# A change to a kernel

A Trainium2 kernel in Tile. Each change is traced through the code before it is run; then its result is given, and at the end why.

## The inputs

From the reference program:

~~~python
D_MODEL = 1024
BATCH = 1
SEQ = 256
DEPTH = 1
GRID_W = 64
CTX_LEN = 256
HEAD_DIM = 64
KV_HEADS = 2
A_HEADS = 8
B_HEADS = 8
GROUP = A_HEADS // KV_HEADS
Q_BLOCK = 128
WINDOW = 128
BAND = Q_BLOCK + 2 * WINDOW
ROPE_HALF = HEAD_DIM // 2
ROPE_THETA = 10000.0
N_EXPERTS = 32
TOP_K = 4
D_EXPERT = D_MODEL
SWIGLU_ALPHA = 1.702
SWIGLU_LIMIT = 7.0
RMS_EPS = 1e-6
ATTN_SCALE = HEAD_DIM ** -0.5
NEG_INF = -1e30
KV_W = KV_HEADS * HEAD_DIM
Q_A = A_HEADS * HEAD_DIM
Q_B = B_HEADS * HEAD_DIM
KV_COLS = 4 * KV_W
IN_COLS = KV_COLS + Q_A + Q_B + 2 * D_MODEL
kernel_name = 'hybrid_gated_gqa_window_moe_dit_block'
_drawn_inputs = setup_inputs
def setup_inputs(seed: int = 0) -> dict:
    key = jax.random.key(seed)
    ks = jax.random.split(key, 22)
    L, D = DEPTH, D_MODEL
    def nrm(k, shape, scale):
        return jax.random.normal(k, shape, jnp.float32) * scale
    return {
        'x': nrm(ks[0], (BATCH, SEQ, D), 1.0),
        'c': nrm(ks[1], (BATCH, D), 1.0),
        'ctx': nrm(ks[2], (BATCH, CTX_LEN, D), 1.0),
        'c_ctx': nrm(ks[3], (D,), 1.0),
        'w_mod': nrm(ks[4], (L, D, 6 * D), 0.5 * D ** -0.5),
        'b_mod': nrm(ks[5], (L, 6 * D), 0.01),
        'norm1_g': 1.0 + nrm(ks[6], (L, D), 0.02),
        'norm2_g': 1.0 + nrm(ks[7], (L, D), 0.02),
        'w_in': nrm(ks[8], (L, D, IN_COLS), D ** -0.5),
        'q_norm_g': 1.0 + nrm(ks[9], (L, HEAD_DIM), 0.02),
        'k_norm_g': 1.0 + nrm(ks[10], (L, HEAD_DIM), 0.02),
        'sink': nrm(ks[11], (L, B_HEADS), 0.5),
        'w_br_a': nrm(ks[12], (L, Q_A, D), Q_A ** -0.5),
        'w_br_b': nrm(ks[13], (L, Q_B, D), Q_B ** -0.5),
        'w_o': nrm(ks[14], (L, D, D), D ** -0.5),
        'w_router': nrm(ks[15], (L, D, N_EXPERTS), D ** -0.5),
        'b_router': nrm(ks[16], (L, N_EXPERTS), 0.01),
        'w_e1': nrm(ks[17], (L, N_EXPERTS, D, 2 * D_EXPERT), D ** -0.5),
        'b_e1': nrm(ks[18], (L, N_EXPERTS, 2 * D_EXPERT), 0.01),
        'w_e2': nrm(ks[19], (L, N_EXPERTS, D_EXPERT, D), D_EXPERT ** -0.5),
        'b_e2': nrm(ks[20], (L, N_EXPERTS, D), 0.01),
        'final_g': 1.0 + nrm(ks[21], (D,), 0.02),
    }
def setup_inputs(seed=0):
    import zlib
    import numpy as np
    out = dict(_drawn_inputs(seed))
    spreads = {}
    factors = {'ctx': 2.775,
     'b_mod': 3.109,
     'norm1_g': 8.0,
     'norm2_g': 3.688,
     'q_norm_g': 8.0,
     'k_norm_g': 8.0,
     'sink': 8.0,
     'b_router': 4.85,
     'b_e1': 23.485,
     'b_e2': 64.0,
     'final_g': 7.346}
    for name, (base, spread) in spreads.items():
        noise = np.random.default_rng([zlib.crc32(name.encode()), seed]).standard_normal(out[name].shape)
        drawn = base * np.exp(spread * noise) if base else spread * noise
        out[name] = __import__('jax').numpy.asarray(drawn.astype(out[name].dtype))
    for name, factor in factors.items():
        out[name] = (out[name] * factor).astype(out[name].dtype)
    return out
~~~

## The kernel

This version passes the check below. Parts that the changes do not touch are left out, as marked.

~~~python
from contextlib import ExitStack
import concourse.bass as bass
import concourse.tile as tile
from concourse import mybir
from concourse._compat import with_exitstack
F32 = mybir.dt.float32
F32R = mybir.dt.float32r
BF16 = mybir.dt.bfloat16
I32 = mybir.dt.int32
AF = mybir.ActivationFunctionType
ALU = mybir.AluOpType
AX = mybir.AxisListType
PSUM = bass.MemoryType.PSUM
DRAM = bass.MemoryType.DRAM
NE = 32
CAP = 64
EPS = 1e-6
ALPHA = 1.702
LIMIT = 7.0
BIG = 1024.0
LOW = -3.0e38
N_RING_A = 6
N_RING_B = 8
C_ID, C_IOTA, C_BD, C_BD2, C_TRI, C_COS, C_SIN, C_MK, C_END = 0, 128, 192, 320, 322, 450, 706, 962, 1218
C_KEEP = 192
V_CC, V_N1G, V_N2G, V_QG, V_BM, V_END = 0, 16, 24, 32, 36, 84
@with_exitstack
def tile_dit_block(ctx: ExitStack, tc: tile.TileContext, xcT, consts, small, rows,
# ... lines 29 to 31 left out
    per = ctx.enter_context(tc.tile_pool(name="per", bufs=1))
    ring_a = ctx.enter_context(tc.tile_pool(name="ring_a", bufs=N_RING_A))
    dram = ctx.enter_context(tc.tile_pool(name="dram", bufs=1, space=DRAM))
    late = ExitStack()
    pieces = []
    for i in range(8):
        pieces.append(("mod0", i, w_mod[0, i]))
    for i in (2, 3, 0, 1, 4, 5):
        pieces.append(("in", i, w_in[i]))
    for u in range(8):
        pieces.append(("in", 6 + u, w_in[6 + u]))
# ... lines 43 to 49 left out
    for e in range(NE):
        for k in range(8):
            pieces.append(("w1", (e, k), w1[e, k]))
        for k in range(4):
            pieces.append(("w2", (e, k), w2[e, k]))
    state = {"next": 0, "a": N_RING_A, "b": 0, "ring_b": None}
    held = {}
    def pump():
        while state["next"] < len(pieces) and (state["a"] or state["b"]):
            kind, idx, src = pieces[state["next"]]
            which = "a" if state["a"] else "b"
            pool = ring_a if which == "a" else state["ring_b"]
            t = pool.tile([128, 2048], F32, name="ring_" + which, tag="ring_" + which)
            nc.sync.dma_start(out=t, in_=src)
            held[kind, idx] = (t, which)
            state[which] -= 1
            state["next"] += 1
    def take(kind, idx):
        return held[kind, idx][0]
    def done(kind, idx):
        state[held.pop((kind, idx))[1]] += 1
        pump()
    fr = ExitStack()
    f1 = fr.enter_context(tc.tile_pool(name="f1", bufs=1))
    ps1 = fr.enter_context(tc.tile_pool(name="ps1", bufs=1, space=PSUM))
    sm = per.tile([128, V_END], F32, name="sm")
    nc.scalar.dma_start(out=sm, in_=small)
    xn = []
    for i in range(2):
        t = f1.tile([128, 4, 512], F32, name="xn", tag="p", bufs=2)
        nc.sync.dma_start(out=t, in_=xcT[:, 4 * i:4 * i + 4, :])
        xn.append(t)
    keep = per.tile([128, C_KEEP], F32, name="keep")
    nc.scalar.dma_start(out=keep, in_=consts[:, 0:C_KEEP])
    cst = f1.tile([128, C_END - C_KEEP], F32, name="cst")
    nc.scalar.dma_start(out=cst, in_=consts[:, C_KEEP:C_END])
    pump()
    sinkb = f1.tile([128, 8], F32, name="sinkb")
    nc.scalar.dma_start(out=sinkb, in_=rows[0:1, 0:8].to_broadcast([128, 8]))
    bmr = f1.tile([128, 512], F32, name="bmr")
# ... lines 90 to 93 left out
    def const(c, n):
        return cst[:, c - C_KEEP:c - C_KEEP + n]
    ones = per.tile([128, 128], F32, name="ones")
    nc.vector.memset(ones, 1.0)
    ones_b = per.tile([128, 128], BF16, name="ones_b")
    nc.vector.memset(ones_b, 1.0)
    eps = per.tile([128, 1], F32, name="eps")
    nc.vector.memset(eps, EPS)
    tri = per.tile([128, 128], BF16, name="tri")
    id_b = f1.tile([128, 128], BF16, name="id_b")
    mk_b = f1.tile([128, 2, 128], BF16, name="mk_b")
    bd, bd2 = const(C_BD, 128), const(C_BD2, 2)
    cos, sin = const(C_COS, 256), const(C_SIN, 256)
    junk = per.tile([128, 1], F32, name="junk")
    cc = sm[:, V_CC:V_CC + 16].rearrange("p (k r) -> p k r", r=2)
    th = f1.tile([128, 8, 2], F32, name="th")
    nc.scalar.activation(out=th, in_=cc, func=AF.Tanh, scale=0.5)
    cmod = f1.tile([128, 8, 32], F32, name="cmod")
# ... lines 112 to 118 left out
    for nm, col in (("q", 0), ("k", 2)):
        tb = f1.tile([128, 2, 256], F32, name="rope_" + nm)
        nc.gpsimd.tensor_scalar(out=tb[:, 0, :], in0=cos, scalar1=sm[:, V_QG + col:V_QG + col + 1],
                                scalar2=None, op0=ALU.mult)
        nc.gpsimd.tensor_scalar(out=tb[:, 1, :], in0=sin, scalar1=sm[:, V_QG + col + 1:V_QG + col + 2],
                                scalar2=None, op0=ALU.mult)
        rope[nm] = (tb[:, 0, :], tb[:, 1, :])
    rope["b"] = (cos, sin)
    nsink = f1.tile([128, 8], F32, name="nsink")
    nc.vector.tensor_scalar(out=nsink, in0=sinkb, scalar1=-1.0, scalar2=None, op0=ALU.mult)
    ssp = ps1.tile([128, 512], F32, name="ssp", tag="y")
    for k in range(8):
        sq = f1.tile([128, 512], F32, name="sq", tag="t2", bufs=3)
        v = xn[k // 4][:, k % 4, :]
        if k % 2:
            nc.vector.tensor_tensor(out=sq, in0=v, in1=v, op=ALU.mult)
        else:
            nc.scalar.activation(out=sq, in_=v, func=AF.Square)
        nc.tensor.matmul(ssp, ones, sq, start=(k == 0), stop=(k == 7))
    rinv = f1.tile([128, 512], F32, name="rinv", tag="t2", bufs=3)
    nc.scalar.activation(out=rinv, in_=ssp, func=AF.Sqrt, bias=eps, scale=1.0 / 1024)
    nc.vector.reciprocal(rinv, rinv)
    for k in range(8):
        v = xn[k // 4][:, k % 4, :]
        (nc.gpsimd if k >= 6 else nc.vector).tensor_tensor(out=v, in0=v, in1=rinv, op=ALU.mult)
    mod_ps, modc = {}, {}
    def mod_step(g, k):
        if k == 0:
            mod_ps[g] = ps1.tile([128, 512], F32, name="mod", tag="mod")
        w = take(f"mod{g}", k)
        for j in range(4):
            nc.tensor.matmul(mod_ps[g][32 * j:32 * j + 32, :], cmod[:, k, :], w[:, 512 * j:512 * j + 512],
                             start=(k == 0), stop=(k == 7))
        done(f"mod{g}", k)
    def mod_turn(g, n_r):
        msb = f1.tile([128, 512], F32, name="msb", tag="t2", bufs=3)
        nc.vector.tensor_copy(msb, mod_ps[g])
        mtp = ps1.tile([128, 4, 128], F32, name="mtp", tag="tp")
        for b in range(4):
            nc.tensor.transpose(mtp[:, b, :], msb[:, 128 * b:128 * b + 128], ident)
        modc[g] = per.tile([128, n_r, 16], F32, name=f"modc{g}")
        bmv = sm[:, V_BM + 16 * g:V_BM + 16 * g + 16].rearrange("p (j b) -> p b j", j=4)
        mtv = mtp.rearrange("p b (j r) -> p b j r", j=4)
        for r in range(n_r):
            nc.vector.tensor_tensor(out=modc[g][:, r, :].rearrange("p (j b) -> p b j", j=4),
                                    in0=mtv[:, :, :, r], in1=bmv, op=ALU.add)
        return msb
    for k in range(8):
        mod_step(0, k)
    mod_turn(0, 2)
    mod0 = modc[0]
    a1 = f1.tile([128, 2, 8], F32, name="a1")
    for r in range(2):
        nc.vector.scalar_tensor_tensor(out=a1[:, r, :], in0=mod0[:, r, 8:16], scalar=1.0,
                                       in1=sm[:, V_N1G:V_N1G + 8], op0=ALU.add, op1=ALU.mult)
    h_hi = [f1.tile([128, 8, 256], F32R, name="hx_hi"), f1.tile([128, 8, 256], F32R, name="hc_hi", tag="hc", bufs=2)]
    h_lo = [f1.tile([128, 8, 256], F32R, name="hx_lo"), f1.tile([128, 8, 256], F32R, name="hc_lo", tag="hc", bufs=2)]
    def modulate(r):
        for k in range(8):
            v = xn[k // 4][:, k % 4, 256 * r:256 * r + 256]
            nc.scalar.activation(out=h_hi[r][:, k, :], in_=v, func=AF.Identity, bias=mod0[:, r, k:k + 1],
                                 scale=a1[:, r, k:k + 1])
            nc.vector.tensor_scalar(out=v, in0=v, scalar1=a1[:, r, k:k + 1], scalar2=mod0[:, r, k:k + 1],
                                    op0=ALU.mult, op1=ALU.add)
            nc.vector.tensor_tensor(out=h_lo[r][:, k, :], in0=v, in1=h_hi[r][:, k, :].bitcast(F32),
                                    op=ALU.subtract)
    n_split = [0]
    def split(pool, src):
        n = n_split[0]
        n_split[0] += 1
        hi = pool.tile([128, 1024], F32R, name="whi", bufs=2)
        lo = pool.tile([128, 1024], F32R, name="wlo", bufs=2)
        nc.scalar.copy(out=hi, in_=src)
        (nc.vector if n % 4 == 3 else nc.gpsimd).tensor_tensor(out=lo, in0=src, in1=hi.bitcast(F32),
                                                               op=ALU.subtract)
        return hi, lo
    def mm3(ps, lt, rt, start, stop):
        nc.tensor.matmul(ps, lt[0], rt[0], start=start, stop=False)
        nc.tensor.matmul(ps, lt[0], rt[1], start=False, stop=False)
        nc.tensor.matmul(ps, lt[1], rt[0], start=False, stop=stop)
    halves = []
    for i in (2, 3, 0, 1, 4, 5, 6, 7, 8, 9, 10, 11, 12, 13):
        halves += [(i, 0), (i, 1)]
    parts = {}
    def prep(n):
        if n < len(halves):
            i, b = halves[n]
            parts[i, b] = split(f1, take("in", i)[:, 1024 * b:1024 * b + 1024])
            if b:
                done("in", i)
    def proj(i, b, rs, ps=None):
        n = halves.index((i, b))
        prep(n + 1)
        w = [t.rearrange("p (k c) -> p k c", k=8) for t in parts.pop((i, b))]
        if ps is None:
            ps = ps1.tile([128, 512], F32, name="mm", tag="mm", bufs=2)
        for r in rs:
            for k in range(8):
                mm3(ps[:, 256 * r:256 * r + 256], [t[:, k, :] for t in w],
                    (h_hi[r][:, k, :], h_lo[r][:, k, :]), k == 0, k == 7)
        return ps
    shuf = [(i + 16) % 32 for i in range(32)]
    Q = f1.tile([128, 8, 2, 256], F32R, name="Q")
    K = f1.tile([128, 2, 2, 2, 512], F32R, name="K")
    vt = f1.tile([128, 4, 256], F32, name="vt")
    ssq = ps1.tile([128, 2, 8], F32, name="ssq", tag="y")
    LO, HI = slice(0, 64), slice(64, 128)
    def rotate(dst, src, nm):
        c, s = rope[nm]
        sh = f1.tile([128, 256], F32, name="sh", tag="t1", bufs=3)
        nc.vector.stream_shuffle(out=sh, in_=src, mask=shuf)
        nc.vector.tensor_tensor(out=dst, in0=src, in1=c, op=ALU.mult)
        nc.gpsimd.tensor_tensor(out=sh, in0=sh, in1=s, op=ALU.mult)
        nc.vector.tensor_tensor(out=dst, in0=dst, in1=sh, op=ALU.add)
    sq_pend = []
    def flush_sq():
        while sq_pend:
            c, sq = sq_pend.pop(0)
            for qt in range(2):
                nc.tensor.matmul(ssq[:, qt, 2 * c:2 * c + 2], sq[:, 128 * qt:128 * qt + 128], bd2,
                                 start=True, stop=True)
    def q_chunk(i, b):
        c = 2 * (i - 2) + b
        ps = proj(i, b, (0,))
        flush_sq()
        if c < 4:
            sq = f1.tile([128, 256], F32, name="sqq", tag="t1", bufs=3)
            nc.scalar.activation(out=sq, in_=ps[:, 0:256], func=AF.Square)
            sq_pend.append((c, sq))
        q = f1.tile([128, 256], F32, name="q", tag="t1", bufs=3)
        rotate(q, ps[:, 0:256], "q" if c < 4 else "b")
        nc.scalar.copy(out=Q[LO, c, 0, :], in_=q[LO])
        nc.scalar.copy(out=Q[HI, c, 1, :], in_=q[HI])
        nc.vector.tensor_tensor(out=Q[HI, c, 0, :], in0=q[LO], in1=Q[LO, c, 0, :].bitcast(F32), op=ALU.subtract)
        nc.vector.tensor_tensor(out=Q[LO, c, 1, :], in0=q[HI], in1=Q[HI, c, 1, :].bitcast(F32), op=ALU.subtract)
    def k_parts(br, k):
        for kv, own, other in ((0, LO, HI), (1, HI, LO)):
            nc.scalar.copy(out=K[own, br, kv, 0, :], in_=k[own])
            nc.vector.tensor_copy(K[other, br, kv, 0, :], k[own])
            nc.vector.tensor_tensor(out=K[own, br, kv, 1, :], in0=k[own],
                                    in1=K[own, br, kv, 0, :].bitcast(F32), op=ALU.subtract)
            nc.gpsimd.tensor_copy(K[other, br, kv, 1, :], K[own, br, kv, 1, :])
    prep(0)
    modulate(0)
    for i in (2, 3):
        for b in range(2):
            q_chunk(i, b)
            if i == 2 and b == 0:
                modulate(1)
    ka = proj(0, 0, (0, 1))
    flush_sq()
    sqk = f1.tile([128, 512], F32, name="sqk", tag="t2", bufs=3)
    nc.scalar.activation(out=sqk, in_=ka, func=AF.Square)
    kb = proj(0, 1, (0, 1))
    ssk = ps1.tile([128, 512], F32, name="ssk", tag="s", bufs=3)
    nc.tensor.matmul(ssk, bd, sqk, start=True, stop=True)
    rs = f1.tile([128, 2, 8], F32, name="rs")
    nc.scalar.activation(out=rs, in_=ssq, func=AF.Sqrt, bias=eps, scale=1.0 / 64)
    rk = f1.tile([128, 512], F32, name="rk", tag="t2", bufs=3)
    nc.scalar.activation(out=rk, in_=ssk, func=AF.Sqrt, bias=eps, scale=1.0 / 64)
    nc.vector.reciprocal(rs, rs)
    nrs = f1.tile([128, 2, 8], F32, name="nrs")
    nc.vector.tensor_scalar(out=nrs, in0=rs, scalar1=-0.125, scalar2=None, op0=ALU.mult)
    nc.vector.tensor_scalar(out=rs, in0=rs, scalar1=0.125, scalar2=None, op0=ALU.mult)
    nc.vector.reciprocal(rk, rk)
    kn = f1.tile([128, 512], F32, name="kn", tag="t2", bufs=3)
    nc.vector.tensor_tensor(out=kn, in0=ka, in1=rk, op=ALU.mult)
    kr = f1.tile([128, 512], F32, name="kr", tag="t2", bufs=3)
    rotate(kr[:, 0:256], kn[:, 0:256], "k")
    nc.vector.tensor_scalar(out=kr[:, 256:512], in0=kn[:, 256:512],
                            scalar1=sm[:, V_QG + 2:V_QG + 3], scalar2=None, op0=ALU.mult)
    k_parts(0, kr)
    kr = f1.tile([128, 512], F32, name="kr", tag="t2", bufs=3)
    rotate(kr[:, 0:256], kb[:, 0:256], "b")
    nc.scalar.copy(out=kr[:, 256:512], in_=kb[:, 256:512])
    k_parts(1, kr)
    vps = [ps1.tile([128, 512], F32, name="vps", tag="mm" if t % 2 else "s", bufs=2 if t % 2 else 3)
           for t in range(4)]
    for b in range(2):
        prep(halves.index((1, b)) + 1)
        w = [t.rearrange("p (k c) -> p k c", k=4) for t in parts.pop((1, b))]
        for t in range(4):
            r, o = t // 2, 128 * (t % 2)
            for kk in range(4):
                k = 4 * b + kk
                mm3(vps[t][:, 0:256], (h_hi[r][:, k, o:o + 128], h_lo[r][:, k, o:o + 128]),
                    (w[0][:, kk, :], w[1][:, kk, :]), k == 0, k == 7)
    for t in range(4):
        nc.scalar.copy(out=vt[:, t, :], in_=vps[t][:, 0:256])
    for i in (4, 5):
        for b in range(2):
            q_chunk(i, b)
    tanh = [per.tile([128, 4, 256], F32, name=f"tanh{i}", tag="t4", bufs=4) for i in range(4)]
    y_hi = per.tile([128, 8, 256], F32R, name="y_hi", tag="y8", bufs=2)
    y_lo = per.tile([128, 8, 256], F32R, name="y_lo", tag="y8", bufs=2)
    P_t, PT_t = {}, {}
    def scores(u, i):
        qt, kv = divmod(i, 2)
        br, c = divmod(u, 4)
        if i == 0:
            P_t[u] = f1.tile([128, 4, 512], F32, name="P", tag="p", bufs=2)
        ps = ps1.tile([128, 512], F32, name="s", tag="s", bufs=3)
        q = Q[:, u, kv, 128 * qt:128 * qt + 128]
        nc.tensor.matmul(ps, q, K[:, br, kv, 0, :], start=True, stop=False)
        nc.tensor.matmul(ps, q, K[:, br, kv, 1, :], start=False, stop=(br == 0))
        if br:
            o = 128 * (1 - qt)
            nc.tensor.matmul(ps[:, o:o + 128], id_b, mk_b[:, qt, :], start=False, stop=True)
        st = f1.tile([128, 4], F32, name="st", tag="st", bufs=8)
        nc.vector.reduce_max(st[:, 0:1], ps, axis=AX.X)
        p = P_t[u][:, i, :]
        if br == 0:
            col = 2 * c + kv
            nc.vector.tensor_tensor(out=st[:, 1:2], in0=st[:, 0:1], in1=nrs[:, qt, col:col + 1], op=ALU.mult)
            nc.scalar.activation(out=p, in_=ps, func=AF.Exp, bias=st[:, 1:2],
                                 scale=rs[:, qt, col:col + 1], accum_out=st[:, 2:3])
        else:
            h = 4 * kv + c
            nc.vector.tensor_scalar(out=st[:, 1:2], in0=st[:, 0:1], scalar1=-0.125,
                                    scalar2=nsink[:, h:h + 1], op0=ALU.mult, op1=ALU.min)
            nc.scalar.activation(out=p, in_=ps, func=AF.Exp, bias=st[:, 1:2], scale=0.125,
                                 accum_out=st[:, 2:3])
            nc.scalar.activation(out=st[:, 3:4], in_=sinkb[:, h:h + 1], func=AF.Exp, bias=st[:, 1:2])
            nc.vector.tensor_tensor(out=st[:, 2:3], in0=st[:, 2:3], in1=st[:, 3:4], op=ALU.add)
        nc.vector.reciprocal(st[:, 2:3], st[:, 2:3])
        nc.vector.tensor_scalar(out=p, in0=p, scalar1=st[:, 2:3], scalar2=None, op0=ALU.mult)
    def turn(u, i):
        qt, kv = divmod(i, 2)
        if i == 0:
            PT_t[u] = f1.tile([128, 2, 4, 256], F32, name="PT", tag="hc", bufs=2)
        p = P_t[u][:, i, :]
        tp = ps1.tile([128, 4, 128], F32, name="tp", tag="tp")
        for kc in range(4):
            nc.tensor.transpose(tp[:, kc, :], p[:, 128 * kc:128 * kc + 128], ident)
        dst = PT_t[u][:, kv, :, 128 * qt:128 * qt + 128]
        if i % 2:
            nc.vector.tensor_copy(dst, tp)
        else:
            nc.scalar.copy(out=dst, in_=tp)
    def weigh(u):
        br = u // 4
        y = ps1.tile([128, 256], F32, name="y", tag="y")
        for kc in range(4):
            for kv in range(2):
                nc.tensor.matmul(y[64 * kv:64 * kv + 64, :],
                                 vt[:, kc, 128 * br + 64 * kv:128 * br + 64 * kv + 64],
                                 PT_t[u][:, kv, kc, :], start=(kc == 0), stop=(kc == 3))
        nc.scalar.copy(out=y_hi[:, u, :], in_=y)
        nc.vector.tensor_tensor(out=y_lo[:, u, :], in0=y, in1=y_hi[:, u, :].bitcast(F32), op=ALU.subtract)
    def gate(u, b):
        m = 2 * u + b
        ps = proj(6 + u, b, (0,))
        nc.scalar.activation(out=tanh[m // 4][:, m % 4, :], in_=ps[:, 0:256], func=AF.Tanh, scale=0.5)
    g2_dram = dram.tile([1, 1024], F32, name="g2_dram")
    for i in range(4):
        scores(0, i)
    for u in range(8):
        for i in range(4):
            if u < 7 and i < 2:
                scores(u + 1, i)
            if i % 2 == 0:
                gate(u, i // 2)
            turn(u, i)
            if u < 7 and i >= 2:
                scores(u + 1, i)
        g = 1 + u // 4
        for j in range(2):
            mod_step(g, 2 * (u % 4) + j)
        if u % 4 == 3:
            msb = mod_turn(g, 1)
            if g == 2:
                nc.vector.tensor_tensor(out=msb[HI], in0=msb[HI], in1=bmr[HI], op=ALU.add)
                for j in range(2):
                    nc.gpsimd.dma_start(out=g2_dram[0:1, 512 * j:512 * j + 512],
                                        in_=msb[64 + 32 * j:65 + 32 * j, :])
        weigh(u)
    nc.scalar.activation(out=junk, in_=eps, func=AF.Sqrt)
    fr.close()
    ring_b = late.enter_context(tc.tile_pool(name="ring_b", bufs=N_RING_B))
    state["ring_b"], state["b"] = ring_b, N_RING_B
    moe = late.enter_context(tc.tile_pool(name="moe", bufs=1))
    mid = ExitStack()
    ps2 = mid.enter_context(tc.tile_pool(name="ps2", bufs=2, space=PSUM))
    x1T = moe.tile([128, 8, 256], F32, name="x1T", tag="x1")
    nc.scalar.dma_start(out=x1T, in_=xcT[:, :, 0:256])
    wr = moe.tile([128, 8, 32], F32, name="wr")
    nc.scalar.dma_start(out=wr, in_=w_r)
    brb = moe.tile([128, 32], F32, name="brb")
    nc.scalar.dma_start(out=brb, in_=rows[0:1, 32:64].to_broadcast([128, 32]))
    pump()
    g2 = moe.tile([128, 1024], F32, name="g2")
    nc.gpsimd.dma_start(out=g2, in_=g2_dram[0:1, :].to_broadcast([128, 1024]))
    be1 = moe.tile([128, 512], F32, name="be1")
    nc.scalar.dma_start(out=be1, in_=b1)
    g1h = moe.tile([128, 8], F32, name="g1h")
    nc.vector.tensor_scalar(out=g1h, in0=modc[1][:, 0, 0:8], scalar1=0.5, scalar2=None, op0=ALU.mult)
    sh2 = modc[1][:, 0, 8:16]
    a2 = moe.tile([128, 8], F32, name="a2")
    nc.vector.scalar_tensor_tensor(out=a2, in0=modc[2][:, 0, 0:8], scalar=1.0, in1=sm[:, V_N2G:V_N2G + 8],
                                   op0=ALU.add, op1=ALU.mult)
    m_hi = moe.tile([128, 8, 256], F32R, name="m_hi", tag="m8", bufs=2)
    m_lo = moe.tile([128, 8, 256], F32R, name="m_lo", tag="m8", bufs=2)
    halves2 = [("br", i, b) for i in range(4) for b in range(2)] + [("wo", i, b) for i in range(4) for b in range(2)]
    def prep2(n):
        if n < len(halves2):
            kind, i, b = halves2[n]
            parts[kind, i, b] = split(moe, take(kind, i)[:, 1024 * b:1024 * b + 1024])
            if b:
                done(kind, i)
    prep2(0)
    for i in range(4):
        t = []
        for br in range(2):
            prep2(2 * i + br + 1)
            w = [v.rearrange("p (k c) -> p k c", k=4) for v in parts.pop(("br", i, br))]
            for mm in range(2):
                m = 2 * i + mm
                ps = ps2.tile([128, 512], F32, name="br", tag="ab"[mm])
                for k in range(4):
                    mm3(ps[:, 0:256], [v[:, k, 128 * mm:128 * mm + 128] for v in w],
                        (y_hi[:, 4 * br + k, :], y_lo[:, 4 * br + k, :]), k == 0, k == 3)
                g = 8 * br + m
                d = moe.tile([128, 256], F32, name="mt", tag="mt", bufs=4)
                nc.vector.scalar_tensor_tensor(out=d, in0=tanh[g // 4][:, g % 4, :], scalar=1.0,
                                               in1=ps[:, 0:256], op0=ALU.add, op1=ALU.mult)
                t.append(d)
        for mm in range(2):
            m = 2 * i + mm
            nc.vector.tensor_tensor(out=t[mm], in0=t[mm], in1=t[2 + mm], op=ALU.add)
            nc.scalar.copy(out=m_hi[:, m, :], in_=t[mm])
            nc.vector.tensor_tensor(out=m_lo[:, m, :], in0=t[mm], in1=m_hi[:, m, :].bitcast(F32), op=ALU.subtract)
    z = per.tile([128, 2, 1024], F32, name="z", tag="y8", bufs=2)
    acc = per.tile([128, 2, 1024], F32, name="acc", tag="y8", bufs=2)
    rl = ps2.tile([128, 512], F32, name="rl", tag="rl", bufs=1)
    rt = moe.tile([128, 2], F32, name="rt")
    mask = moe.tile([128, 2, 32], F32, name="mask")
    mask_b = moe.tile([128, 2, 32], BF16, name="mask_b")
    comb = moe.tile([128, 2, 32], F32, name="comb")
    rankm = moe.tile([128, 2, 32], F32, name="rankm")
    lb = moe.tile([128, 32], F32, name="lb")
    def stats(m, zt, sq):
        tp = ps2.tile([128, 4, 128], F32, name="tz", tag="tp", bufs=2)
        for tb in range(2):
            s = slice(128 * tb, 128 * tb + 128)
            nc.tensor.matmul(rl[:, 64 + tb:65 + tb], sq[:, s], ones[:, 0:1], start=(m == 0 and tb == 0),
                             stop=(m == 7), skip_group_check=True)
            nc.tensor.matmul(rl[:, 32 * tb:32 * tb + 32], zt[:, s], wr[:, m, :], start=False, stop=(m == 7),
                             skip_group_check=True)
        for tb in range(2):
            nc.tensor.transpose(tp[:, tb, :], zt[:, 128 * tb:128 * tb + 128], ident)
        nc.scalar.copy(out=z[:, :, 128 * m:128 * m + 128], in_=tp[:, 0:2, :])
    pend = None
    for m in range(8):
# ... lines 472 to 474 left out
        ps = ps2.tile([128, 512], F32, name="o", tag="ab"[m % 2])
# ... lines 476 to 481 left out
        sq = moe.tile([128, 256], F32, name="sq2", tag="mt", bufs=4)
        nc.scalar.activation(out=sq, in_=x1T[:, m, :], func=AF.Square)
        zt = moe.tile([128, 256], F32, name="zt", tag="mt", bufs=4)
        nc.vector.tensor_scalar(out=zt, in0=x1T[:, m, :], scalar1=a2[:, m:m + 1], scalar2=None, op0=ALU.mult)
        pend = (m, zt, sq)
        if m == 1:
            lp = ps2.tile([128, 512], F32, name="lp", tag="x", bufs=1)
# ... lines 489 to 493 left out
    be2 = moe.tile([32, 1024], F32, name="be2", tag="whi", bufs=2)
# ... lines 495 to 498 left out
    lg = moe.tile([128, 2, 40], F32, name="lg")
    rp = moe.tile([128, 2, 40], F32, name="rp")
    m8 = moe.tile([128, 2, 8], F32, name="top8")
    nm = moe.tile([128, 2, 2], F32, name="nm")
# ... lines 503 to 514 left out
    rk2 = ps2.tile([128, 512], F32, name="rk2", tag="x", bufs=1)
    cp = ps2.tile([128, 512], F32, name="cp", tag="rl", bufs=1)
# ... lines 517 to 523 left out
    XT, YY, TT, SS = {}, {}, {}, {}
    def pick(p):
        S = moe.tile([128, 2, 128], F32, name="S", tag="S", bufs=2)
        for tb in range(2):
            for j in range(2):
                e = 2 * p + j
                nc.vector.tensor_scalar(out=S[:, tb, 64 * j:64 * j + 64], in0=iota,
                                        scalar1=rankm[:, tb, e:e + 1], scalar2=rt[:, tb:tb + 1],
                                        op0=ALU.is_equal, op1=ALU.mult)
        SS[p] = S
# ... lines 534 to 537 left out
    cmax = moe.tile([128, 1], F32, name="cmax")
    cint = moe.tile([128, 1], I32, name="cint")
# ... lines 540 to 542 left out
    ps3 = late.enter_context(tc.tile_pool(name="ps3", bufs=1, space=PSUM))
    def gather(p):
        S = SS.pop(p)
        XT[p] = per.tile([128, 8, 128], F32, name="XT", tag="t4", bufs=4)
        for h in range(2):
            xp = ps3.tile([128, 4, 128], F32, name="xg", tag="xg", bufs=2)
# ... lines 549 to 556 left out
    def spread(p):
        sw = moe.tile([128, 2, 128], F32, name="SW", tag="SW", bufs=1)
# ... lines 559 to 564 left out
        tp = ps3.tile([128, 4, 128], F32, name="tq", tag="tp")
        for tb in range(2):
            nc.tensor.transpose(tp[:, tb, :], sw[:, tb, :], ident)
        TT[p] = moe.tile([128, 2, 128], F32, name="TT", tag="TT", bufs=2)
        nc.scalar.copy(out=TT[p], in_=tp[:, 0:2, :])
    TMP = {}
    def gemm1(e):
        p, j = divmod(e, 2)
        u = ps3.tile([128, 2, 512], F32, name="u", tag="u")
# ... lines 574 to 585 left out
        t = moe.tile([128, 4, 512], F32, name="tmp", tag="m8", bufs=2)
# ... lines 587 to 595 left out
    def act_turn(e):
        t = TMP.pop(e)
        tp = ps3.tile([128, 4, 128], F32, name="ta", tag="tp")
        for b in range(4):
            nc.tensor.transpose(tp[:, b, :], t[:, 0, 128 * b:128 * b + 128], ident)
        aT = t[:, 3, :].rearrange("p (b s) -> p b s", b=4)
        nc.scalar.copy(out=aT, in_=tp)
        return aT
    def gemm2(e, aT):
        p, j = divmod(e, 2)
        y = ps3.tile([128, 512], F32, name="y", tag="y")
        if j == 0:
            YY[p] = per.tile([128, 1024], F32, name="YY", tag="t4", bufs=4)
# ... lines 609 to 620 left out
    def scatter(p):
        XT.pop(p)
        t, y = TT.pop(p), YY.pop(p)
        for tb in range(2):
            for h in range(2):
                s = slice(512 * h, 512 * h + 512)
                sp = ps3.tile([128, 512], F32, name="sp", tag="sp", bufs=2)
                nc.tensor.matmul(sp, t[:, tb, :], y[:, s], start=True, stop=True)
                nc.vector.tensor_tensor(out=acc[:, tb, s], in0=acc[:, tb, s], in1=sp, op=ALU.add)
    def settle():
# ... lines 631 to 638 left out
        ctp = ps3.tile([128, 512], F32, name="ctp", tag="tp")
        combT = moe.tile([32, 256], F32, name="combT")
# ... lines 641 to 643 left out
        for tb in range(2):
            for h in range(2):
                s = slice(512 * h, 512 * h + 512)
                tp = ps3.tile([128, 4, 128], F32, name="tx", tag="sp", bufs=2)
# ... lines 648 to 650 left out
                bp = ps3.tile([128, 512], F32, name="bp", tag="xg", bufs=2)
                nc.tensor.matmul(bp, combT[:, 128 * tb:128 * tb + 128], be2[:, s], start=True, stop=True)
                t = moe.tile([128, 512], F32, name="bt", tag="wlo", bufs=2)
# ... lines 654 to 671 left out
    fg = moe.tile([128, 1024], F32, name="fg", tag="x1")
# ... lines 673 to 676 left out
    with tc.If(cnt > CAP):
        over = moe.tile([128, 2, 32], F32, name="over")
        od = dram.tile([2, 32, 128], F32, name="od")
# ... lines 680 to 685 left out
        def ring(w):
            n = "ring_" + w
            return (ring_a if w == "a" else ring_b).tile([128, 2048], F32, name=n, tag=n)
        h2T = ring("a").rearrange("p (k t) -> p k t", k=8)
        for tb in range(2):
            nc.vector.tensor_scalar(out=z[:, tb, :], in0=z[:, tb, :], scalar1=rt[:, tb:tb + 1], scalar2=None,
                                    op0=ALU.mult)
            for k in range(8):
                tp = ps3.tile([128, 4, 128], F32, name="th", tag="tp")
                nc.tensor.transpose(tp[:, 0, :], z[:, tb, 128 * k:128 * k + 128], ident)
                nc.vector.tensor_scalar(out=h2T[:, k, 128 * tb:128 * tb + 128], in0=tp[:, 0, :],
                                        scalar1=sh2[:, k:k + 1], scalar2=None, op0=ALU.add)
        def body(e):
            ws = []
            for k in range(8):
                w = ring("b")
                nc.sync.dma_start(out=w, in_=w1[bass.ds(e, 1), k].rearrange("e p n -> (e p) n"))
                ws.append(w)
            vs = []
            for k in range(4):
                w = ring("a")
                nc.sync.dma_start(out=w, in_=w2[bass.ds(e, 1), k].rearrange("e p n -> (e p) n"))
                vs.append(w.rearrange("p (k c) -> p k c", k=2))
            cv = moe.tile([128, 2], F32, name="cv")
            for tb in range(2):
                nc.sync.dma_start(out=cv[:, tb:tb + 1], in_=od[tb][bass.ds(e, 1)].rearrange("e t -> t e"))
            bb = ring("a")
            bsrc = b1.rearrange("(e c) n -> e (c n)", c=4)
            nc.sync.dma_start(out=bb, in_=bsrc[bass.ds(e, 1)].to_broadcast([128, 2048]))
            for tb in range(2):
                aT = per.tile([128, 8, 128], F32, name="ATd", tag="t4", bufs=4)
                for ch in range(4):
                    u = ps3.tile([128, 512], F32, name="ud", tag="xg", bufs=2)
# ... lines 719 to 721 left out
                    t = moe.tile([128, 4, 512], F32, name="tmp", tag="m8", bufs=2)
                    ub, a = t[:, 0, :], t[:, 1, :]
                    nc.vector.tensor_tensor(out=ub, in0=u, in1=bb[:, 512 * ch:512 * ch + 512], op=ALU.add)
                    nc.vector.tensor_scalar(out=ub[:, 0:256], in0=ub[:, 0:256], scalar1=LIMIT, scalar2=None,
                                            op0=ALU.min)
                    nc.scalar.activation(out=a[:, 0:256], in_=ub[:, 0:256], func=AF.Sigmoid, scale=ALPHA)
                    nc.vector.tensor_scalar(out=ub[:, 256:512], in0=ub[:, 256:512], scalar1=LIMIT, scalar2=-LIMIT,
                                            op0=ALU.min, op1=ALU.max)
# ... lines 730 to 732 left out
                    tp = ps3.tile([128, 4, 128], F32, name="td", tag="tp")
                    for b in range(2):
                        nc.tensor.transpose(tp[:, b, :], a[:, 256 + 128 * b:384 + 128 * b], ident)
                    nc.scalar.copy(out=aT[:, 2 * ch:2 * ch + 2, :], in_=tp[:, 0:2, :])
                for h in range(2):
                    s = slice(512 * h, 512 * h + 512)
                    y = ps3.tile([128, 512], F32, name="yd", tag="sp", bufs=2)
                    for k in range(8):
                        nc.tensor.matmul(y, aT[:, k, :], vs[k // 2][:, k % 2, s], start=(k == 0), stop=(k == 7))
                    t = moe.tile([128, 512], F32, name="bt", tag="wlo", bufs=2)
# ... lines 743 to 747 left out
    fin = moe.tile([128, 2, 4], F32, name="fin")
    for tb in range(2):
        res = per.tile([128, 1024], F32, name="res", tag="t4", bufs=4)
# ... lines 751 to 776 left out
def _pack(a):
# ... lines 778 to 788 left out
    small[:, V_QG:V_QG + 4] = np.stack([np.tile(v, 2) for v in (qg, qg[swap], kg, kg[swap])], 1)
# ... lines 790 to 820 left out
_ORDER = ["xcT", "consts", "small", "rows", "w_mod", "w_in", "w_br", "w_o", "w_r",
          "w1", "b1", "w2", "b2"]
def kernel(**inputs):
    import concourse.bacc as bacc
    from concourse.bass_utils import run_bass_kernel_spmd
    arrays = _pack(inputs)
    nc = bacc.Bacc("TRN2", target_bir_lowering=False, num_devices=1)
    args = [nc.dram_tensor(n, arrays[n].shape, F32, kind="ExternalInput").ap() for n in _ORDER]
    args.append(nc.dram_tensor("out", (256, 1024), F32, kind="ExternalOutput").ap())
    with tile.TileContext(nc) as tc:
        tile_dit_block(tc, *args)
    r = run_bass_kernel_spmd(nc, [arrays], core_ids=[0])
    return r.results[0]["out"].reshape(1, 256, 1024)
~~~

## The check

Each version is built for the chip and then run in the instruction-level simulator with its race detector on. The run must end, and the outputs must be finite and agree with the reference within bounds. A version can fail by a data race, a semaphore race, a deadlock, NaN or inf, wrong values, a read of memory that it has not written, or a refusal by the build. The simulator fills memory that was never written with NaN and refuses most reads of bytes that still belong to an earlier tile. Tile gives a tile its slot at its first write; tiles of one tag take their slots in the order in which the code first writes them, while other ready work may be reordered; a deadlock over slots is found when the kernel is built. The race detector takes semaphore waits and drains, with what follows from them, as order. Queue order serves between TensorE's matmuls and transposes, except in the row-tile case below; on another engine it does not order a compute instruction's write after an earlier compute instruction's read, whatever the distance. It also counts as data races, when nothing orders them, two engines on one PSUM bank and 32-partition quadrant, reads included; two matmuls from different row tiles of one tiling mode into one bank and quadrant; and two Pool instructions in which different Q7 cores both read or both write the same 16 partitions, the cores being counted from each operand's start partition. A wait on an engine's compute instruction covers its earlier compute instructions. Most reads of SBUF or PSUM bytes last written under another tensor's name are refused, padding included.

## Change 1, to the kernel above

~~~diff
--- before.py
+++ after.py
@@ -19,8 +19,8 @@
 LIMIT = 7.0
 BIG = 1024.0
 LOW = -3.0e38
-N_RING_A = 6
-N_RING_B = 8
+N_RING_A = 5
+N_RING_B = 9
 C_ID, C_IOTA, C_BD, C_BD2, C_TRI, C_COS, C_SIN, C_MK, C_END = 0, 128, 192, 320, 322, 450, 706, 962, 1218
 C_KEEP = 192
 V_CC, V_N1G, V_N2G, V_QG, V_BM, V_END = 0, 16, 24, 32, 36, 84
@@ -36,7 +36,7 @@
     pieces = []
     for i in range(8):
         pieces.append(("mod0", i, w_mod[0, i]))
-    for i in (2, 3, 0, 1, 4, 5):
+    for i in (2, 3, 0, 4, 5, 1):
         pieces.append(("in", i, w_in[i]))
     for u in range(8):
         pieces.append(("in", 6 + u, w_in[6 + u]))
@@ -150,10 +150,12 @@
             nc.tensor.matmul(mod_ps[g][32 * j:32 * j + 32, :], cmod[:, k, :], w[:, 512 * j:512 * j + 512],
                              start=(k == 0), stop=(k == 7))
         done(f"mod{g}", k)
-    def mod_turn(g, n_r):
+    def mod_copy(g):
         msb = f1.tile([128, 512], F32, name="msb", tag="t2", bufs=3)
         nc.vector.tensor_copy(msb, mod_ps[g])
-        mtp = ps1.tile([128, 4, 128], F32, name="mtp", tag="tp")
+        return msb
+    def mod_turn(g, n_r, msb):
+        mtp = ps1.tile([128, 4, 128], F32, name="mtp", tag="tp", bufs=2)
         for b in range(4):
             nc.tensor.transpose(mtp[:, b, :], msb[:, 128 * b:128 * b + 128], ident)
         modc[g] = per.tile([128, n_r, 16], F32, name=f"modc{g}")
@@ -162,10 +164,9 @@
         for r in range(n_r):
             nc.vector.tensor_tensor(out=modc[g][:, r, :].rearrange("p (j b) -> p b j", j=4),
                                     in0=mtv[:, :, :, r], in1=bmv, op=ALU.add)
-        return msb
     for k in range(8):
         mod_step(0, k)
-    mod_turn(0, 2)
+    mod_turn(0, 2, mod_copy(0))
     mod0 = modc[0]
     a1 = f1.tile([128, 2, 8], F32, name="a1")
     for r in range(2):
@@ -173,8 +174,8 @@
                                        in1=sm[:, V_N1G:V_N1G + 8], op0=ALU.add, op1=ALU.mult)
     h_hi = [f1.tile([128, 8, 256], F32R, name="hx_hi"), f1.tile([128, 8, 256], F32R, name="hc_hi", tag="hc", bufs=2)]
     h_lo = [f1.tile([128, 8, 256], F32R, name="hx_lo"), f1.tile([128, 8, 256], F32R, name="hc_lo", tag="hc", bufs=2)]
-    def modulate(r):
-        for k in range(8):
+    def modulate(r, ks):
+        for k in ks:
             v = xn[k // 4][:, k % 4, 256 * r:256 * r + 256]
             nc.scalar.activation(out=h_hi[r][:, k, :], in_=v, func=AF.Identity, bias=mod0[:, r, k:k + 1],
                                  scale=a1[:, r, k:k + 1])
@@ -183,13 +184,13 @@
             nc.vector.tensor_tensor(out=h_lo[r][:, k, :], in0=v, in1=h_hi[r][:, k, :].bitcast(F32),
                                     op=ALU.subtract)
     n_split = [0]
-    def split(pool, src):
+    def split(pool, src, nb, share):
         n = n_split[0]
         n_split[0] += 1
-        hi = pool.tile([128, 1024], F32R, name="whi", bufs=2)
-        lo = pool.tile([128, 1024], F32R, name="wlo", bufs=2)
+        hi = pool.tile([128, 1024], F32R, name="whi", bufs=nb)
+        lo = pool.tile([128, 1024], F32R, name="wlo", bufs=nb)
         nc.scalar.copy(out=hi, in_=src)
-        (nc.vector if n % 4 == 3 else nc.gpsimd).tensor_tensor(out=lo, in0=src, in1=hi.bitcast(F32),
+        (nc.vector if n % share == share - 1 else nc.gpsimd).tensor_tensor(out=lo, in0=src, in1=hi.bitcast(F32),
                                                                op=ALU.subtract)
         return hi, lo
     def mm3(ps, lt, rt, start, stop):
@@ -197,13 +198,13 @@
         nc.tensor.matmul(ps, lt[0], rt[1], start=False, stop=False)
         nc.tensor.matmul(ps, lt[1], rt[0], start=False, stop=stop)
     halves = []
-    for i in (2, 3, 0, 1, 4, 5, 6, 7, 8, 9, 10, 11, 12, 13):
+    for i in (2, 3, 0, 4, 5, 1, 6, 7, 8, 9, 10, 11, 12, 13):
         halves += [(i, 0), (i, 1)]
     parts = {}
     def prep(n):
         if n < len(halves):
             i, b = halves[n]
-            parts[i, b] = split(f1, take("in", i)[:, 1024 * b:1024 * b + 1024])
+            parts[i, b] = split(f1, take("in", i)[:, 1024 * b:1024 * b + 1024], 3, 4)
             if b:
                 done("in", i)
     def proj(i, b, rs, ps=None):
@@ -258,56 +259,6 @@
             nc.vector.tensor_tensor(out=K[own, br, kv, 1, :], in0=k[own],
                                     in1=K[own, br, kv, 0, :].bitcast(F32), op=ALU.subtract)
             nc.gpsimd.tensor_copy(K[other, br, kv, 1, :], K[own, br, kv, 1, :])
-    prep(0)
-    modulate(0)
-    for i in (2, 3):
-        for b in range(2):
-            q_chunk(i, b)
-            if i == 2 and b == 0:
-                modulate(1)
-    ka = proj(0, 0, (0, 1))
-    flush_sq()
-    sqk = f1.tile([128, 512], F32, name="sqk", tag="t2", bufs=3)
-    nc.scalar.activation(out=sqk, in_=ka, func=AF.Square)
-    kb = proj(0, 1, (0, 1))
-    ssk = ps1.tile([128, 512], F32, name="ssk", tag="s", bufs=3)
-    nc.tensor.matmul(ssk, bd, sqk, start=True, stop=True)
-    rs = f1.tile([128, 2, 8], F32, name="rs")
-    nc.scalar.activation(out=rs, in_=ssq, func=AF.Sqrt, bias=eps, scale=1.0 / 64)
-    rk = f1.tile([128, 512], F32, name="rk", tag="t2", bufs=3)
-    nc.scalar.activation(out=rk, in_=ssk, func=AF.Sqrt, bias=eps, scale=1.0 / 64)
-    nc.vector.reciprocal(rs, rs)
-    nrs = f1.tile([128, 2, 8], F32, name="nrs")
-    nc.vector.tensor_scalar(out=nrs, in0=rs, scalar1=-0.125, scalar2=None, op0=ALU.mult)
-    nc.vector.tensor_scalar(out=rs, in0=rs, scalar1=0.125, scalar2=None, op0=ALU.mult)
-    nc.vector.reciprocal(rk, rk)
-    kn = f1.tile([128, 512], F32, name="kn", tag="t2", bufs=3)
-    nc.vector.tensor_tensor(out=kn, in0=ka, in1=rk, op=ALU.mult)
-    kr = f1.tile([128, 512], F32, name="kr", tag="t2", bufs=3)
-    rotate(kr[:, 0:256], kn[:, 0:256], "k")
-    nc.vector.tensor_scalar(out=kr[:, 256:512], in0=kn[:, 256:512],
-                            scalar1=sm[:, V_QG + 2:V_QG + 3], scalar2=None, op0=ALU.mult)
-    k_parts(0, kr)
-    kr = f1.tile([128, 512], F32, name="kr", tag="t2", bufs=3)
-    rotate(kr[:, 0:256], kb[:, 0:256], "b")
-    nc.scalar.copy(out=kr[:, 256:512], in_=kb[:, 256:512])
-    k_parts(1, kr)
-    vps = [ps1.tile([128, 512], F32, name="vps", tag="mm" if t % 2 else "s", bufs=2 if t % 2 else 3)
-           for t in range(4)]
-    for b in range(2):
-        prep(halves.index((1, b)) + 1)
-        w = [t.rearrange("p (k c) -> p k c", k=4) for t in parts.pop((1, b))]
-        for t in range(4):
-            r, o = t // 2, 128 * (t % 2)
-            for kk in range(4):
-                k = 4 * b + kk
-                mm3(vps[t][:, 0:256], (h_hi[r][:, k, o:o + 128], h_lo[r][:, k, o:o + 128]),
-                    (w[0][:, kk, :], w[1][:, kk, :]), k == 0, k == 7)
-    for t in range(4):
-        nc.scalar.copy(out=vt[:, t, :], in_=vps[t][:, 0:256])
-    for i in (4, 5):
-        for b in range(2):
-            q_chunk(i, b)
     tanh = [per.tile([128, 4, 256], F32, name=f"tanh{i}", tag="t4", bufs=4) for i in range(4)]
     y_hi = per.tile([128, 8, 256], F32R, name="y_hi", tag="y8", bufs=2)
     y_lo = per.tile([128, 8, 256], F32R, name="y_lo", tag="y8", bufs=2)
@@ -317,7 +268,7 @@
         br, c = divmod(u, 4)
         if i == 0:
             P_t[u] = f1.tile([128, 4, 512], F32, name="P", tag="p", bufs=2)
-        ps = ps1.tile([128, 512], F32, name="s", tag="s", bufs=3)
+        ps = ps1.tile([128, 512], F32, name="s", tag="s", bufs=2)
         q = Q[:, u, kv, 128 * qt:128 * qt + 128]
         nc.tensor.matmul(ps, q, K[:, br, kv, 0, :], start=True, stop=False)
         nc.tensor.matmul(ps, q, K[:, br, kv, 1, :], start=False, stop=(br == 0))
@@ -347,7 +298,7 @@
         if i == 0:
             PT_t[u] = f1.tile([128, 2, 4, 256], F32, name="PT", tag="hc", bufs=2)
         p = P_t[u][:, i, :]
-        tp = ps1.tile([128, 4, 128], F32, name="tp", tag="tp")
+        tp = ps1.tile([128, 4, 128], F32, name="tp", tag="tp", bufs=2)
         for kc in range(4):
             nc.tensor.transpose(tp[:, kc, :], p[:, 128 * kc:128 * kc + 128], ident)
         dst = PT_t[u][:, kv, :, 128 * qt:128 * qt + 128]
@@ -369,8 +320,59 @@
         m = 2 * u + b
         ps = proj(6 + u, b, (0,))
         nc.scalar.activation(out=tanh[m // 4][:, m % 4, :], in_=ps[:, 0:256], func=AF.Tanh, scale=0.5)
+    prep(0)
+    modulate(0, range(8))
+    for i in (2, 3):
+        for b in range(2):
+            q_chunk(i, b)
+            j = 2 * (i - 2) + b
+            modulate(1, range(2 * j, 2 * j + 2))
+    ka = proj(0, 0, (0, 1), ps1.tile([128, 512], F32, name="ka", tag="s", bufs=2))
+    flush_sq()
+    sqk = f1.tile([128, 512], F32, name="sqk", tag="t2", bufs=3)
+    nc.scalar.activation(out=sqk, in_=ka, func=AF.Square)
+    ssk = ps1.tile([128, 512], F32, name="ssk", tag="tp", bufs=2)
+    kb = proj(0, 1, (0, 1), ps1.tile([128, 512], F32, name="kb", tag="s", bufs=2))
+    nc.tensor.matmul(ssk, bd, sqk, start=True, stop=True)
+    rs = f1.tile([128, 2, 8], F32, name="rs")
+    nc.scalar.activation(out=rs, in_=ssq, func=AF.Sqrt, bias=eps, scale=1.0 / 64)
+    rk = f1.tile([128, 512], F32, name="rk", tag="t2", bufs=3)
+    nc.scalar.activation(out=rk, in_=ssk, func=AF.Sqrt, bias=eps, scale=1.0 / 64)
+    nc.vector.reciprocal(rs, rs)
+    nrs = f1.tile([128, 2, 8], F32, name="nrs")
+    nc.vector.tensor_scalar(out=nrs, in0=rs, scalar1=-0.125, scalar2=None, op0=ALU.mult)
+    nc.vector.tensor_scalar(out=rs, in0=rs, scalar1=0.125, scalar2=None, op0=ALU.mult)
+    nc.vector.reciprocal(rk, rk)
+    kn = f1.tile([128, 512], F32, name="kn", tag="t2", bufs=3)
+    nc.vector.tensor_tensor(out=kn, in0=ka, in1=rk, op=ALU.mult)
+    kr = f1.tile([128, 512], F32, name="kr", tag="t2", bufs=3)
+    rotate(kr[:, 0:256], kn[:, 0:256], "k")
+    nc.vector.tensor_scalar(out=kr[:, 256:512], in0=kn[:, 256:512],
+                            scalar1=sm[:, V_QG + 2:V_QG + 3], scalar2=None, op0=ALU.mult)
+    k_parts(0, kr)
+    kr = f1.tile([128, 512], F32, name="kr", tag="t2", bufs=3)
+    rotate(kr[:, 0:256], kb[:, 0:256], "b")
+    nc.scalar.copy(out=kr[:, 256:512], in_=kb[:, 256:512])
+    k_parts(1, kr)
+    for i in (4, 5):
+        for b in range(2):
+            q_chunk(i, b)
+    for i in range(2):
+        scores(0, i)
+    vps = [ps1.tile([128, 512], F32, name="vps", tag="mm" if t % 2 else "tp", bufs=2) for t in range(4)]
+    for b in range(2):
+        prep(halves.index((1, b)) + 1)
+        w = [t.rearrange("p (k c) -> p k c", k=4) for t in parts.pop((1, b))]
+        for t in range(4):
+            r, o = t // 2, 128 * (t % 2)
+            for kk in range(4):
+                k = 4 * b + kk
+                mm3(vps[t][:, 0:256], (h_hi[r][:, k, o:o + 128], h_lo[r][:, k, o:o + 128]),
+                    (w[0][:, kk, :], w[1][:, kk, :]), k == 0, k == 7)
+    for t in range(4):
+        nc.scalar.copy(out=vt[:, t, :], in_=vps[t][:, 0:256])
     g2_dram = dram.tile([1, 1024], F32, name="g2_dram")
-    for i in range(4):
+    for i in range(2, 4):
         scores(0, i)
     for u in range(8):
         for i in range(4):
@@ -385,13 +387,16 @@
         for j in range(2):
             mod_step(g, 2 * (u % 4) + j)
         if u % 4 == 3:
-            msb = mod_turn(g, 1)
+            msb = mod_copy(g)
+            weigh(u)
+            mod_turn(g, 1, msb)
             if g == 2:
                 nc.vector.tensor_tensor(out=msb[HI], in0=msb[HI], in1=bmr[HI], op=ALU.add)
                 for j in range(2):
                     nc.gpsimd.dma_start(out=g2_dram[0:1, 512 * j:512 * j + 512],
                                         in_=msb[64 + 32 * j:65 + 32 * j, :])
-        weigh(u)
+        else:
+            weigh(u)
     nc.scalar.activation(out=junk, in_=eps, func=AF.Sqrt)
     fr.close()
     ring_b = late.enter_context(tc.tile_pool(name="ring_b", bufs=N_RING_B))
@@ -422,7 +427,7 @@
     def prep2(n):
         if n < len(halves2):
             kind, i, b = halves2[n]
-            parts[kind, i, b] = split(moe, take(kind, i)[:, 1024 * b:1024 * b + 1024])
+            parts[kind, i, b] = split(moe, take(kind, i)[:, 1024 * b:1024 * b + 1024], 2, 2)
             if b:
                 done(kind, i)
     prep2(0)
~~~

### Trace

1. The hunks in the diff's order.
   - `N_RING_A` goes 6 to 5 and `N_RING_B` 8 to 9. This touches the pools `ring_a` and `ring_b`, with 8 KiB per partition per slot.
   - The `in` pieces are ordered 2, 3, 0, 4, 5, 1.
   - `mod_turn` splits into `mod_copy` (tag `t2`) and `mod_turn(g, n_r, msb)`. Tag `tp` gets `bufs=2`.
   - `modulate` takes a range `ks`.
   - `split` takes `nb` and `share`: 3 and 4 in `f1`, 2 and 2 in `moe`.
   - `halves` is reordered like the pieces.
   - The Q/K/V block moves below `gate`. Tag `s` goes 3 to 2, `ka` and `kb` go to `s`, `ssk` to `tp`, and `vps` to `tp`/`mm`. Value projection now comes after chunks 4 and 5 and after `scores(0, 0..1)`.
   - For u = 3 and 7, `weigh(u)` runs between `mod_copy` and `mod_turn`.
   - `prep2` passes 2, 2.

2. PSUM in `ps1`: before, y 1 + mod 1 + tp 1 + mm 2 + s 3 = 8 banks. After, y 1 + mod 1 + tp 2 + mm 2 + s 2 = 8. Every `tp` call (`mtp`, `tp`, `ssk`, `vps`) says 2. It fits exactly the 8 banks of the Trainium skill's PSUM page.

3. SBUF: in the front, `ring_a` loses 8192 bytes, while `whi` and `wlo` gain one 4096-byte slot each. Net zero. Later, 5 + 9 = 14 ring slots equal 6 + 8, and `moe` keeps `nb` = 2, matching `be2` (tag `whi`, bufs=2) and `bt` (tag `wlo`, bufs=2). No growth.

4. Does the piece order match consumption? `halves` gives 2, 3, 0, 4, 5, 1, 6. `proj(5, 1)` is index 9 and calls `prep(10)` = (1,0). The vps loop calls `prep(11)` = (1,1), which runs `done("in", 1)`, then `prep(12)` = (6,0). `gate(0, 0)` calls `prep(13)` = (6,1). At `prep(10)` the parts (5,1) and (1,0) are alive, two of three slots. Each `take` meets one of the three oldest held pieces, so 5 slots suffice for the stream. Lines 43 to 49 are left out, but they are unchanged.

5. `modulate(1, ...)`: j = 0, 1, 2, 3 gives ranges 0-1, 2-3, 4-5, 6-7. All eight k of `h_hi[1]` and `h_lo[1]` are written before `proj(0, 0, (0, 1))`. A slot of `xn` (tag `p`) then passes to `P_t[0]` at `scores(0, 0)`, after the last `modulate` read. Closed by program position.

6. Could tag `s` lock with two slots? `ka` and `kb` take both. `ka` is read by `sqk` and `kn`, and `kb` by `rotate` and the copy, all before `scores(0, 0)`. `ssk` is first written after `kb`'s matmuls, in `tp`, whose earlier user `mtp` for g = 0 is long read. `rk` reads it before `vps` needs `tp`. Nothing waits backwards.

7. The vps tiles: first writes are t = 0 (tp), 1 (mm), 2 (tp), 3 (mm). Before them `mm` held the q chunks' `ps`, read by `rotate`. No `turn` or `gate` falls between the two `b` passes, and `prep` uses no PSUM. The four copies into `vt` release them before `turn(0, 0)`. `vt` is complete before `weigh(0)`. `PT` takes the `hc` slots after the last `h_hi[1]` read.

8. Is `scores(0, 0..1)` fed? It reads `Q[:, 0]`, `K[:, 0]`, `nrs`, `rs`: all written above in the moved block. `Q` for u = 4..7 is written by chunks 4 and 5, also above it. `scores` is defined before the block now.

9. `ssq` in tag `y`: the last write is `flush_sq()` after `ka`, with chunk 3 pending; then `rs` reads it. Chunks 4-7 append nothing because of `if c < 4`. `weigh(0)` takes the slot later. For u = 3, `mod_copy` reads bank `mod`, `weigh` uses `y`, and `mod_turn` uses `tp`: separate banks. For g = 2, `msb` is read by transposes and then changed in place, a dependency that Tile tracks. `mod_copy(2)` is traced before `modc[2]` is needed by `a2`.

10. `split` with share 2 alternates Vector and GpSimd, operands in SBUF, F32 and F32R. Both engines already ran this instruction, and its output is written under `wlo`. PSUM is not involved.

11. The ring counts elsewhere. In the main expert stream, `which` picks a or b by free count: 14 slots for 12 pieces per expert. That holds.

12. Inside `tc.If(cnt > CAP)` the code uses ring tiles without `state`. `h2T = ring("a")` is one tile. In `body(e)`: eight `ring("b")` tiles, with 9 slots enough. Then four `ring("a")` tiles for `vs`, then `bb = ring("a")`. That is 1 + 4 + 1 = 6 tiles of tag `ring_a`. The old constant was 6; the new one is 5.

13. Can any of the five be released before `bb`'s first write? The `vs` tiles are read only by `nc.tensor.matmul(y, aT[:, k, :], vs[k // 2][:, k % 2, s], ...)`. That `aT` is filled from `tp` of `a`, which comes from `ub`, written by `tensor_tensor(out=ub, in0=u, in1=bb[...])`. So releasing a `vs` slot needs `bb`, and `bb` needs a slot.

14. Does `h2T` free its slot first? It is written before the body and is the transposed token input that `body` must multiply with `ws` into `u`. Lines 719 to 721, which fill `u`, are left out, but no printed line reads `h2T` anywhere else, and `ws` has no other printed reader either. It is built for all 32 experts and both `tb`, so it lives through the loop, past `bb`'s write. With slots h2T, vs0, vs1, vs2, vs3 all occupied, `bb`'s DMA has no slot.

15. Does the branch need to be taken? Tile schedules an `If` body as a unit at build time, and slots are allotted there. The cycle bb → vs slot → y matmul → aT → ub → bb is met whatever `cnt` is.

16. Weighing: the front hunks close. The shrunken `ring_a` against six live tiles in the overflow branch is certain on every schedule, given that `h2T` is read in the expert body. The forecast is a slot deadlock found when the kernel is built, ahead of any value or race question.

Verdict before the run: it deadlocks (chance of passing: 5 in 100).

### Result

The version deadlocked.

~~~text
DeadlockException: Deadlock detected!
Tile ring_a_6756 (needed by I-6757, InstDMACopy from kernel.py::719) is waiting for a slot of tag 'ring_a' (without tag= or offset=, a tile's tag is its name) of pool 'ring_a' (bufs=5); all of that tag's slots are held by ring_a_6666, ring_a_6745, ring_a_6747, ring_a_6749, ring_a_6751.
If the tiles on a line above must be live at the same time, raise bufs= for their tag or give some of them another tag.
  line 835, in kernel: with tile.TileContext(nc) as tc:
~~~

## Trying a fix

Steps 12 to 14 found it: ring_a_6756 is `bb`, ring_a_6666 is `h2T`, and 6745, 6747, 6749, 6751 are `vs`, filling bufs=5. A sixth slot is needed; `ring_b` has 9 and `body` uses 8, so `bb` can move there.

~~~diff
--- before.py
+++ after.py
@@ -715,5 +715,5 @@
             for tb in range(2):
                 nc.sync.dma_start(out=cv[:, tb:tb + 1], in_=od[tb][bass.ds(e, 1)].rearrange("e t -> t e"))
-            bb = ring("a")
+            bb = ring("b")
             bsrc = b1.rearrange("(e c) n -> e (c n)", c=4)
             nc.sync.dma_start(out=bb, in_=bsrc[bass.ds(e, 1)].to_broadcast([128, 2048]))
~~~

The overflow branch then holds `h2T` and four `vs` tiles in the 5 slots of `ring_a`, and eight `ws` tiles and `bb` in the 9 of `ring_b`. Both counts are exact, so a ring tile in a left-out line would break them. The SBUF total and the tile shape stay as they were. The remaining risk is a race or slot fault in the reordered front that the build failure hid, though its slots and banks count out. Chance of passing: 88 in 100.

The patched version passed the check.

The patch cures the fault for the check and keeps every hunk of the change; the patched version was not run on a chip. It gives up the spare ninth `ring_b` slot inside `body`, where `ws` and `bb` now fill all nine. `h2T = ring("b")` would give the same counts, 5 and 9. The pass covers the front hunks only together; no run tested one alone.

## Why change 1 failed

Tiles of one tag that must be live together need as many slots as there are tiles; the build's message states this rule. Before the change, `N_RING_A = 6` gave the overflow branch exactly one slot for each of its six `ring_a` tiles, with none to spare. With `bb` in `ring_b`, each tile held at once again has its own slot.

On a chip. The build stops while the instructions are being ordered, so no program exists and nothing reaches a chip.

The trace in hindsight. The forecast was right. Step 12 decided it by counting six `ring_a` tiles against five slots, and step 13 closed the cycle by showing that freeing a `vs` slot needs `bb`.

Step 13's link from `ub` to `a` rests in part on left-out lines (730 to 732). Step 14 inferred the read of `h2T` from left-out lines, and took 32 experts from a loop call that is not printed. The five holders in the message support that lifetime, and the cycle needs only one pass of the body. Step 4 rested in part on left-out piece lines. Step 15 holds in that the build stopped before any value of `cnt` existed.

The patched version keeps all the front hunks and passed, so what steps 2 to 10 conclude for them together is borne out in the simulator for its run.

To carry over. When a change lowers the `bufs` of a tag, for example to give its slots to another pool, count in every user of that tag, rarely taken branches included, the tiles that must be live at once, and compare the count with the new `bufs`.
